# A change to a kernel

A Trainium2 kernel in Tile. Each change is traced through the code before it is run; then its result is given, and at the end why.

## The inputs

From the reference program:

~~~python
D_MODEL = 1024
BATCH = 1
SEQ = 1024
DEPTH = 1
DEC_BATCH = 8
DEC_SEQ = 4
PAST_LEN = 8192
PAGE_SIZE = 128
HEAD_DIM = 64
N_HEADS_A = 8
N_KV_A = 2
N_IDX_HEADS = 8
D_IDX = 64
TOPK_MAX = 256
N_HEADS_B = 8
D_A = N_HEADS_A * HEAD_DIM
D_B = N_HEADS_B * HEAD_DIM
D_MIX = D_A + D_B
D_PLE = 256
N_BUCKETS = 32
MAX_DISTANCE = 128
ROPE_BASE = 10000.0
RET_CHUNK = 128
Q_BLOCK = 128
EPS = 1e-6
SPLIT_SIZES = (D_A, N_KV_A * HEAD_DIM, N_KV_A * HEAD_DIM, N_IDX_HEADS * D_IDX, D_IDX, N_IDX_HEADS, D_A, D_B, D_B, D_B, D_B)
D_IN = D_A + 2 * N_KV_A * HEAD_DIM + N_IDX_HEADS * D_IDX + D_IDX + N_IDX_HEADS + D_A + 4 * D_B
kernel_name = 'hymba_dsa_retention_step'
_drawn_inputs = setup_inputs
def setup_inputs(seed: int = 0) -> dict:
    key = jax.random.key(seed)
    ks = jax.random.split(key, 20)
    f32 = jnp.float32
    n_pages = PAST_LEN // PAGE_SIZE
    n_used = DEC_BATCH * n_pages
    n_pool = n_used + max(1, n_used // 4)
    perm = jax.random.permutation(ks[0], n_pool)[:n_used]
    page_table = perm.reshape(DEC_BATCH, n_pages).astype(jnp.int32)
    nrm = lambda k, shape, s: jax.random.normal(k, shape, f32) * s
    return {
        'x_prompt': nrm(ks[1], (BATCH, SEQ, D_MODEL), 1.0),
        'x_sample': nrm(ks[2], (DEC_BATCH, DEC_SEQ, D_MODEL), 1.0),
        'cache_k': nrm(ks[3], (DEPTH, n_pool, PAGE_SIZE, N_KV_A, HEAD_DIM), 1.0),
        'cache_v': nrm(ks[4], (DEPTH, n_pool, PAGE_SIZE, N_KV_A, HEAD_DIM), 1.0),
        'cache_kidx': nrm(ks[5], (DEPTH, n_pool, PAGE_SIZE, D_IDX), 1.0),
        'state_ret': nrm(ks[6], (DEPTH, DEC_BATCH, N_HEADS_B, HEAD_DIM, HEAD_DIM), 0.5),
        'page_table': page_table,
        'p_prompt': nrm(ks[7], (DEPTH, BATCH, SEQ, D_PLE), 1.0),
        'p_sample': nrm(ks[8], (DEPTH, DEC_BATCH, DEC_SEQ, D_PLE), 1.0),
        'rel_bias': nrm(ks[9], (N_BUCKETS, N_HEADS_A), 0.1),
        'w_in': nrm(ks[10], (DEPTH, D_MODEL, D_IN), D_MODEL ** -0.5),
        'w_out': nrm(ks[11], (DEPTH, D_MIX, D_MODEL), D_MIX ** -0.5),
        'g_pre': 1.0 + nrm(ks[12], (DEPTH, D_MODEL), 0.01),
        'g_post': 1.0 + nrm(ks[13], (DEPTH, D_MODEL), 0.01),
        'w_ple_up': nrm(ks[14], (DEPTH, D_PLE, D_MODEL), D_PLE ** -0.5),
        'w_ple_gate': nrm(ks[15], (DEPTH, D_MODEL, D_MODEL), D_MODEL ** -0.5),
    }
def setup_inputs(seed=0):
    import zlib
    import numpy as np
    out = dict(_drawn_inputs(seed))
    spreads = {}
    factors = {'rel_bias': 8.0, 'g_pre': 3.671, 'g_post': 8.0}
    for name, (base, spread) in spreads.items():
        noise = np.random.default_rng([zlib.crc32(name.encode()), seed]).standard_normal(out[name].shape)
        drawn = base * np.exp(spread * noise) if base else spread * noise
        out[name] = __import__('jax').numpy.asarray(drawn.astype(out[name].dtype))
    for name, factor in factors.items():
        out[name] = (out[name] * factor).astype(out[name].dtype)
    return out
~~~

## The kernel

This version passes the check below. Parts that the changes do not touch are left out, as marked.

~~~python
import math
from contextlib import ExitStack
import numpy as np
import concourse.bass as bass
import concourse.tile as tile
from concourse import mybir
from concourse._compat import with_exitstack
F32 = mybir.dt.float32
F32R = mybir.dt.float32r
BF16 = mybir.dt.bfloat16
I32 = mybir.dt.int32
U16 = mybir.dt.uint16
AF = mybir.ActivationFunctionType
ALU = mybir.AluOpType
AX = mybir.AxisListType
PSUM = bass.MemoryType.PSUM
T = 1024
NTB = 8
NS = 32
# ... lines 20 to 24 left out
TOPK = 256
# ... lines 26 to 34 left out
def _const_table():
# ... lines 36 to 50 left out
    put("slots", np.tile(np.arange(256.0), (128, 1)))
# ... lines 52 to 79 left out
    same = (s[:, None] // 4) == (s[None, :] // 4)
# ... lines 81 to 98 left out
    put("group", (p[:, None] % 32 == p[None, :] % 32) * 1.0)
# ... lines 100 to 105 left out
def tile_step(ctx: ExitStack, tc: tile.TileContext, I, O):
# ... lines 107 to 117 left out
    psum_phase(S=2, b=2, t=2)
    dram = ctx.enter_context(tc.tile_pool(name="dram", bufs=1, space=bass.MemoryType.DRAM))
    cp = ctx.enter_context(pool("cp"))
    kept = {}
    def bank(name, tag="b"):
        if tag in kept.get("tags", ()):
            return kept["pool"].tile([128, 512], F32, tag="s", bufs=1, name=name)
        return psum["pool"].tile([128, 512], F32, tag=tag, bufs=psum["bufs"][tag], name=name)
    def pair(name):
        return psum["pool"].tile([128, 1024], F32, tag="S", bufs=psum["bufs"]["S"], name=name)
    cst = cp.tile([128, CW], F32, name="cst")
    def C(name, rows=128):
        o, w = _CW[name]
        return cst[:rows, o:o + w]
    ident = C("ident")
# ... lines 133 to 155 left out
    def make_toep(tz):
# ... lines 157 to 159 left out
        nc.gpsimd.tensor_copy(rb16, rb[:, None, :].to_broadcast([32, 16, 8]))
        onehot = tz.tile([32, 384], F32, name="onehot")
        nc.sync.dma_start(onehot, I["const"][:32, CW:CW + 384])
        pt = bank("ptz", "t")
# ... lines 164 to 166 left out
        nc.sync.dma_start(toep_d.rearrange("(a r) h c -> (r h) a c", a=8),
                          tw[:, None, :].to_broadcast([128, 8, 384]))
# ... lines 169 to 185 left out
    def rstd_of(ss, rows, scale, name, sp):
        v = sp.tile(list(ss.shape), F32, tag="rs_v", bufs=2, name=f"rv_{name}")
        nc.vector.tensor_scalar(v[:rows], ss[:rows], scale, EPS, op0=ALU.mult, op1=ALU.add)
        y = sp.tile(list(ss.shape), F32, tag="rs_y", bufs=2, name=f"ry_{name}")
        z = sp.tile(list(ss.shape), F32, tag="rs_z", bufs=2, name=f"rz_{name}")
# ... lines 191 to 197 left out
    def proj_b(w, c0, m, consume, groups=(0, 1, 2)):
        hi, lo = w[:2]
        for g in groups:
            pt = bank("pb")
# ... lines 202 to 216 left out
    def mm_s(pt, a, w, n, sp, name, kc=KC):
# ... lines 218 to 221 left out
        t = sp.tile([NS, 256], F32, tag="sumh", bufs=1, name=f"sh_{name}")
# ... lines 223 to 238 left out
    lastidx = lp.tile([128, 8], I32, name="lastidx")
    kidx = lp.tile([128, 16], I32, name="kidx")
    tq = lp.tile([128, NS], F32, name="tq")
    nq = lp.tile([128, NS], F32, name="nq")
    oaT = cp.tile([128, 4, NS], F32, name="oaT")
# ... lines 244 to 247 left out
    def load_pt():
        ptp = lp
        pti = ptp.tile([128, 2, 8], I32, name="pti")
# ... lines 251 to 259 left out
        nc.vector.tensor_scalar(lastidx, lf, 128.0, C("prow"), op0=ALU.mult, op1=ALU.add)
        kf = ptp.tile([128, 8], F32, name="kf")
        nc.vector.tensor_scalar(kf, ptf, 2.0, C("half"), op0=ALU.mult, op1=ALU.add)
        for a in range(2):
            nc.vector.tensor_scalar(kidx[:, a * 8:a * 8 + 8], kf, 2.0, float(a), op0=ALU.mult, op1=ALU.add)
        bi = ptp.tile([128, 2, 8], I32, name="bi")
# ... lines 266 to 330 left out
    def use_kv(g, pt, outs, outp, new):
# ... lines 332 to 334 left out
        tp = bank("kvt", "t")
# ... lines 336 to 364 left out
    def units():
        def triple(w, c0, use):
            for g in range(3):
                proj_b(w, c0, 128, use, (g,))
                yield
        w = [load_w("qa0", wcols((QA, 256))), load_w("qa1", wcols((QA + 256, 256)))]
        loads = [("kava", KA), ("ga0", GA), ("ga1", GA + 256), None]
        for i in range(5):
            for a in range(2):
# ... lines 374 to 376 left out
                yield from triple(w[i], a * 128, use)
# ... lines 378 to 386 left out
    with pool("ix", side="right") as ix:
# ... lines 388 to 390 left out
        def use_ki(g, pt):
# ... lines 392 to 397 left out
            for i in range(0, n, 128):
                tb, rows = g * 3 + i // 128, min(128, n - i)
                tp = bank("kt", "t")
# ... lines 401 to 404 left out
        def index_scores(qb, qis, each=None):
# ... lines 406 to 420 left out
            nc.gpsimd.affine_select(sc[:, qb * 128:], sc[:, qb * 128:], pattern=[[-1, 128]],
                                    compare_op=ALU.is_ge, fill=LOW, base=0, channel_multiplier=1)
# ... lines 423 to 436 left out
        def norm_x(i):
# ... lines 438 to 442 left out
            nc.scalar.activation(junk, xt, AF.Square, accum_out=ss[:rows])
# ... lines 444 to 449 left out
                xin[i + 4] = load_x(i + 4)
        warm = ix.tile([128, 1], F32, name="warm")
        nc.vector.memset(warm, 0.0)
        nc.scalar.activation(warm, warm, AF.Sqrt)
        for i in range(2):
            xin[i] = load_x(i)
        nc.sync.dma_start(gpre, I["g_pre"].to_broadcast([128, D]))
        nc.sync.dma_start(cst[:, :128], I["const"][:, :128])
        xin[2] = load_x(2)
        wki = (ix.tile([128, KC, 72], F32R, name="wkih"),
               ix.tile([128, KC, 72], F32R, name="wkil"))
        raw = score[:, :KC * 72].rearrange("p (k c) -> p k c", c=72)
        nc.sync.dma_start(raw, w_in[:, KI:KI + 72].rearrange("(k p) c -> p k c", p=128))
        nc.gpsimd.tensor_copy(wki[0], raw)
        nc.gpsimd.tensor_tensor(wki[1], raw, wki[0].bitcast(F32), op=ALU.subtract)
        wt = [load_w("qi0", wcols((QI, 256)))]
        def project(g):
            proj_b(wki, 0, 72, use_ki, (g,))
            qis = ix.tile([128, 8, 384], F32R, tag="qis", bufs=2, name=f"qis{g}")
            qiss.append(qis)
            for j in range(4):
                yield
                proj_b(wt[j // 2], (j % 2) * 128, 128,
                       lambda g, pt, j=j: (q_stack(qis[:, 2 * j:2 * j + 2, :], 0.125, g, pt),
                                           q_sample_index(j, pt) if g == 2 else None), (g,))
        qiss = []
        for i in range(3, 6):
            xin[i] = load_x(i)
        for i in range(3):
            norm_x(i)
        wt.append(load_w("qi1", wcols((QI + 256, 256))))
        nc.sync.dma_start(cst[:, 128:], I["const"][:, 128:CW])
        todo = list(range(3, 9))
        def early():
            for ch in "nnnppppp|nnnsppp|":
                if ch == 'n' and todo:
                    norm_x(todo.pop(0))
                elif ch == 'p':
                    next(prj[0], None)
                elif ch == '|':
                    for _ in prj.pop(0):
                        pass
                elif ch == 's':
                    index_scores(2, qiss[0])
        prj = [project(0), project(1)]
        early()
        while prj:
            for _ in prj.pop(0):
                pass
        while todo:
            norm_x(todo.pop(0))
        load_pt()
        make_toep(ix)
        last = project(2)
        pace = [0.0]
        def more():
            pace[0] += 0.2
            while pace[0] >= 1:
                pace[0] -= 1
                next(last, None)
        for qb in (3, 4, 5):
            index_scores(qb, qiss[1], more)
        for _ in last:
            pass
        nc.sync.dma_start(O["kidx_prompt"][0, 0].rearrange("(b p) d -> p b d", p=128), ktok[:, :8, :64])
        nc.sync.dma_start(O["kidx_sample"].rearrange("o b t d -> (o b t) d"), ktok[:NS, 8, :64])
        unit(0)
        for qb in (6, 7):
            index_scores(qb, qiss[2], lambda: unit(0.7))
    bss_ = ExitStack()
    bs = bss_.enter_context(pool("bs", side="right"))
    x16 = mask
# ... lines 522 to 527 stand in the diff
        u16 = score.bitcast(U16).rearrange("p (n two) -> p n two", two=2)
        cnt = bs.tile([128, NB], F32, name="cnt")
        tb_ = bs.tile([128, NB], I32, name="tbits")
        cand = bs.tile([128, NB], I32, name="cand")
        gb = bs.tile([128, NB], I32, name="gb")
        t16 = bs.tile([128, NB], I32, name="t16")
        need = bs.tile([128, NB], F32, name="need")
        c65 = bs.tile([128, NB], F32, name="c65")
        sg = bs.tile([128, NB], F32, name="sg")
        v = bs.tile([128, NB], F32, name="v")
        cf = bs.tile([128, NB], F32, name="cf")
        ge = bs.tile([128, NB], F32, name="ge")
        V = nc.vector
        def count(src, thr, op, scale=None):
            for j, o, n in lens[::-1]:
                t = thr if isinstance(thr, float) else thr[:, j:j + 1]
                if scale and j >= NB - NA:
                    js = bs.tile([128, 2 * T], BF16, tag="rk", bufs=1, name="js")
                    nc.scalar.activation(js[:, :n], src[:, o:o + n], AF.Sign, bias=t, scale=-scale,
                                         accum_out=cnt[:, j:j + 1])
                    continue
                jk = bs.tile([128, T], BF16, tag="jk", bufs=1, name="jk")
                V.tensor_scalar(jk[:, :n], src[:, o:o + n], t, None, op0=op, op1=ALU.add,
                                accum_out=cnt[:, j:j + 1])
            if scale:
                a = slice(NB - NA, NB)
                V.scalar_tensor_tensor(cnt[:, a], cnt[:, a], -0.5, C("halfn")[:, a], op0=ALU.mult, op1=ALU.add)
        for j, o, n in lens:
            V.tensor_copy(x16[:, o:o + n], s16[:, o:o + n, 1])
        yield
        count(x16, 0.0, ALU.is_ge)
        V.tensor_scalar(tb_, cnt, float(TOPK), -1.0, op0=ALU.is_lt, op1=ALU.mult)
        V.tensor_scalar(c65, cnt, float(TOPK), 65535.0, op0=ALU.is_lt, op1=ALU.mult)
        V.tensor_scalar(sg, cnt, float(TOPK), -2.0, op0=ALU.is_lt, op1=ALU.mult)
        V.tensor_scalar(sg, sg, 1.0, None, op0=ALU.add)
        yield
        V.tensor_scalar(cand, tb_, 1 << 30, None, op0=ALU.bitwise_xor)
        for bit in range(30, 15, -1):
            count(x16, cand.bitcast(F32), ALU.is_ge, 1.0 + 2.0 ** -10)
            V.tensor_scalar(gb, cnt, float(TOPK), float(1 << bit), op0=ALU.is_lt, op1=ALU.mult)
            if bit > 16:
                V.scalar_tensor_tensor(cand, gb, 1 << (bit - 1), cand, op0=ALU.bitwise_xor, op1=ALU.bitwise_xor)
            else:
                V.tensor_tensor(tb_, cand, gb, op=ALU.bitwise_xor)
            yield
        V.tensor_scalar(t16, tb_, 16, 16, op0=ALU.arith_shift_right, op1=ALU.arith_shift_left)
        tf = t16.bitcast(F32)
        count(x16, tf, ALU.is_gt)
        V.tensor_scalar(need, cnt, -1.0, float(TOPK), op0=ALU.mult, op1=ALU.add)
        yield
        for j, o, n in lens:
            jj = slice(j, j + 1)
            lw = bs.tile([128, T], U16, tag="eq", bufs=1, name="lw")
            V.tensor_scalar(lw[:, :n], u16[:, o:o + n, 0], c65[:, jj], sg[:, jj],
                            op0=ALU.subtract, op1=ALU.mult)
# ... lines 583 to 597 stand in the diff
        for j, o, n in lens:
            jj = slice(j, j + 1)
            sc = score[:, o:o + n]
            gt = bs.tile([128, T], BF16, tag="jk", bufs=1, name="gt")
            eq = bs.tile([128, T], BF16, tag="eq", bufs=1, name="eq")
            rk = bs.tile([128, T], F32, tag="rk", bufs=1, name="rk")
            V.tensor_scalar(gt[:, :n], sc, tf[:, jj], None, op0=ALU.is_gt, op1=ALU.add,
                            accum_out=cnt[:, jj])
            V.tensor_scalar(need[:, jj], cnt[:, jj], -1.0, float(TOPK), op0=ALU.mult, op1=ALU.add)
            V.tensor_scalar(eq[:, :n], sc, tf[:, jj], None, op0=ALU.is_equal)
            V.tensor_tensor_scan(rk[:, :n], eq[:, :n], eq[:, :n], 0.0, op0=ALU.add, op1=ALU.bypass)
            V.scalar_tensor_tensor(eq[:, :n], rk[:, :n], need[:, jj], eq[:, :n], op0=ALU.is_le, op1=ALU.mult)
# ... lines 610 to 615 stand in the diff
            next(gen, None)
    sx = sxs.enter_context(pool("sx", side="right"))
    wcol = sx.tile([128, 8], F32, name="wcol")
    wst = sx.tile([128, 8, 32], F32, name="wst")
    nc.sync.dma_start(wi_d, wi[:NS, 8, :])
    for a in range(4):
        nc.sync.dma_start(wcol[32 * a:32 * a + 32], bass.AP(tensor=wi_d.tensor, offset=wi_d.offset,
                                                            ap=[[1, 32], [32, 8]]))
    nc.vector.tensor_tensor(wst, wcol[:, :, None].to_broadcast([128, 8, 32]),
                            C("wsel")[:, None, :].to_broadcast([128, 8, 32]), op=ALU.mult)
    pn = bank("pn", "t")
    for h in range(8):
        nc.tensor.matmul(pn[:NS, h * 32:h * 32 + 32], qsn[:, h, :], kis, start=True, stop=True)
    rn = sx.tile([NS, 8, NS], F32, name="rn")
    nc.scalar.activation(rn, pn[:NS, :256].rearrange("p (h k) -> p h k", h=8), AF.Relu)
    nc.vector.tensor_tensor(rn, rn, wi[:NS, 8, :][:, :, None].to_broadcast([NS, 8, NS]), op=ALU.mult)
    nc.vector.tensor_reduce(newsc, rn.rearrange("p h k -> p k h"), axis=AX.X, op=ALU.add)
    nc.vector.tensor_tensor(newsc, newsc, C("nvalid", 32), op=ALU.mult)
    nc.vector.tensor_tensor(newsc, newsc, C("nfill", 32), op=ALU.add)
    pages = I["cache_kidx"][0].rearrange("n (a r) d -> (n a) (r d)", a=4)
    pend = []
    def head_sum(b, rls):
        py = bank("py")
        last_ = nc.tensor.matmul(py[96:128, :], wst[:, b, :], rls[3], start=True, stop=True)
        with tc.issue_after(last_.ins):
            for i in range(3):
                nc.tensor.matmul(py[32 * i:32 * i + 32, :], wst[:, b, :], rls[i], start=True, stop=True)
        ys = sx.tile([128, 512], F32, tag="ys", bufs=2, name="ys")
        nc.scalar.copy(ys, py)
        nc.sync.dma_start(xt_d[b], ys)
        pend.append(lambda: by_key(b, ys))
    def by_key(b, ys):
        pt = bank("pxt", "t")
        for i in range(4):
            nc.tensor.transpose(pt[:, i * 128:(i + 1) * 128], ys[:, i * 128:(i + 1) * 128], ident)
        xe = sx.tile([128, 4, 4, 4, 4], F32, tag="xe", bufs=1, name="xe")
        pv = pt.rearrange("p (r i e) -> p r i e", r=4, i=4)
        for t in range(4):
            nc.vector.tensor_copy(xe[:, t].rearrange("p i r u -> p r i u"), pv[:, :, :, t * 4:t * 4 + 4])
        nc.sync.dma_start(xs_d[:, b * 256:b * 256 + 256], xe.rearrange("p t i r u -> p (t i r u)"))
    def later():
        if pend:
            pend.pop(0)()
    for b in range(8):
        rls = []
        for a in range(2):
            kx = sx.tile([128, 2048], F32, tag="kx", bufs=2, name="kx")
            nc.gpsimd.indirect_dma_start(
                out=kx, out_offset=None, in_=pages,
                in_offset=bass.IndirectOffsetOnAxis(ap=kidx[:, a * 8 + b:a * 8 + b + 1], axis=0))
            for up in range(2):
                pt = pair("ptx")
                kT = sx.tile([128, 1024], F32, tag="kT", bufs=2, name="kT")
                for u2 in range(2):
                    for i in range(4):
                        r2 = up * 8 + i * 2 + u2
                        c0 = u2 * 512 + i * 128
                        nc.tensor.transpose(pt[:, c0:c0 + 128], kx[:, r2 * 128:(r2 + 1) * 128], ident)
                nc.scalar.copy(kT, pt)
                po = bank("pox", "t")
                for u2 in range(2):
                    nc.tensor.matmul(po[u2 * 64:u2 * 64 + 64, :], qbd[:, b, :], kT[:, u2 * 512:u2 * 512 + 512],
                                     start=True, stop=True)
                rl = sx.tile([128, 512], F32, tag="rl", bufs=6, name="rl")
                nc.scalar.activation(rl, po, AF.Relu)
                rls.append(rl)
            later()
            tickb[0] += 1.5
            while tickb[0] >= 1:
                tickb[0] -= 1
                step(bp)
# ... lines 687 to 693 left out
    NX = 2048 + NS
    stk = ExitStack()
    def bisect_sample():
        V = nc.vector
        ss_ = stk.enter_context(pool("sst", side="right"))
        Xt = ss_.tile([128, NX], F32, name="Xt")
        u16 = ss_.tile([128, NX], U16, name="su16")
        jk = ss_.tile([128, NX], BF16, name="sjk")
        lw = jk.bitcast(U16)
# ... lines 703 to 708 left out
        bits = ss_.tile([128, 2], I32, name="sbits")
        nc.sync.dma_start(jk.bitcast(F32)[:, :128], I["const"][:, CW + 384:CW + 512])
        groupr = ss_.tile([128, 128], F32R, name="groupr")
        nc.gpsimd.tensor_copy(groupr, jk.bitcast(F32)[:, :128])
        group = groupr.bitcast(F32)
        cand, gb = (bits[:, i:i + 1] for i in range(2))
        sm = ss_.tile([128, 11], F32, name="ssm")
        cnt, sg, ng, c65, tu, v, need, te, k1, k2, bias = (sm[:, i:i + 1] for i in range(11))
        sgn = ss_.tile([128, 4], F32R, name="sgn")
        ct = cand.bitcast(F32)
        q1 = slice(0, NS)
        def count(thr, op):
            V.tensor_scalar(jk, Xt, thr, None, op0=op, op1=ALU.add, accum_out=cnt)
            t = bank("stot", "t")[:, 0:1]
            nc.tensor.matmul(t, group, cnt, start=True, stop=True)
            return t
        def signs(src, bias, j):
            with nc.allow_low_precision(reason="whole numbers up to NX"):
                nc.scalar.activation(jk, src, AF.Sign, bias=bias, accum_out=sgn[:, j:j + 1])
        def totals():
            t = bank("stot", "t")[:, 0:4]
            nc.tensor.matmul(t, groupr, sgn, start=True, stop=True)
            return t
        def search(src, k, mid):
            s = float(1 << 14)
            b = None
            V.memset(mid, 2 * s - 0.5)
            pre = ss_.tile([128, 4], F32, tag="pre", bufs=2, name="pre")
            for j in range(2):
                nc.gpsimd.memset(pre[:, j:j + 1], 0.5 - (3 - 2 * j) * s)
            for r in range(8):
                if r:
                    b = pre[:, 2:4]
                    for j in range(2):
                        nc.scalar.activation(b[:, j:j + 1], up, AF.Identity, bias=pre[:, j:j + 1], scale=-2.0 * s)
                        signs(src, b[:, j:j + 1], j)
                    if r < 7:
                        pre = ss_.tile([128, 4], F32, tag="pre", bufs=2, name="pre")
                        for j in range(2):
                            nc.gpsimd.tensor_scalar(pre[:, j:j + 1], b[:, j:j + 1], 0.75 * s * (1 - 2 * j), None,
                                                    op0=ALU.add)
                else:
                    for j in range(2):
                        signs(src, pre[:, j:j + 1], j)
                    p0, pre = pre, ss_.tile([128, 4], F32, tag="pre", bufs=2, name="pre")
                    for j in range(2):
                        nc.gpsimd.tensor_scalar(pre[:, j:j + 1], p0[:, j:j + 1], 0.75 * s * (1 - 2 * j), None,
                                                op0=ALU.add)
                c2 = ss_.tile([128, 5], F32, tag="c2", bufs=2, name="c2")
                part = -float(NX)
                for j, c, w in ((0, 0, 704), (1, 704, 688), (2, 1392, 688)):
                    jv = ss_.tile([128, 704], BF16, tag="jv", bufs=1, name="jv")
                    V.tensor_scalar(jv[:, :w], src[:, c:c + w], mid, None, op0=ALU.is_ge, op1=ALU.add,
                                    accum_out=c2[:, j:j + 1])
                    to = c2[:, 3 + j:4 + j] if j < 2 else sgn[:, 2:3]
                    with nc.allow_low_precision(reason="whole numbers up to NX"):
                        V.tensor_scalar(to, c2[:, j:j + 1], 2.0, part, op0=ALU.mult, op1=ALU.add)
                    part = to
                t = totals()
                st = ss_.tile([128, 4], F32, tag="st4", bufs=2, name="st4")
                up = st[:, 3:4]
                nc.scalar.activation(st[:, 0:3], t[:, 0:3], AF.Sign, bias=k, accum_out=up)
                V.scalar_tensor_tensor(mid, up, s / 2, mid, op0=ALU.mult, op1=ALU.add)
                s /= 4
                yield
        hi16 = Xt.bitcast(U16).rearrange("p (n two) -> p n two", two=2)
        V.memset(sgn.bitcast(F32), 0.0)
        V.memset(k1, float(4 * NX - 2 * TOPK + 1))
        V.tensor_scalar(lw, hi16[:, :, 1], float(1 << 15), float((1 << 15) - 1), op0=ALU.is_ge, op1=ALU.mult)
        V.scalar_tensor_tensor(u16, lw, 1 << 15, hi16[:, :, 1], op0=ALU.bitwise_xor, op1=ALU.bitwise_xor)
        yield
        yield from search(u16, k1, tu)
# ... lines 781 to 787 stand in the diff
        V.tensor_scalar(lw, hi16[:, :, 0], c65, sg, op0=ALU.subtract, op1=ALU.mult)
        V.scalar_tensor_tensor(u16, u16, tu, lw, op0=ALU.is_equal, op1=ALU.mult)
# ... lines 790 to 796 stand in the diff
        V.tensor_scalar(cand, cand, 16, None, op0=ALU.logical_shift_left)
        V.tensor_tensor(cand, cand, gb, op=ALU.bitwise_xor)
        tot = count(ct, ALU.is_gt)
        V.tensor_scalar(need, tot, -1.0, float(TOPK), op0=ALU.mult, op1=ALU.add)
        V.tensor_scalar(jk[:, :2048], Xt[:, :2048], ct, None, op0=ALU.is_equal, op1=ALU.add, accum_out=cnt)
        tot = bank("stot", "t")[:, 0:1]
        nc.tensor.matmul(tot, group, cnt, start=True, stop=True)
        V.tensor_copy(te, tot)
        tf = ct[q1]
        need, te = need[q1], te[q1]
        for src, dst in ((tf, tq), (need, nq)):
            t = bank("tbc", "t")
            nc.tensor.transpose(t[:, :NS], src.to_broadcast([NS, 128]), ident[:NS, :NS])
            V.tensor_copy(dst, t[:, :NS])
        xn = Xt[:NS, 2048:]
        sel, eq, rk = (jk.bitcast(F32)[:NS, i * NS:i * NS + NS] for i in range(3))
        V.tensor_scalar(sel, xn, tf, None, op0=ALU.is_gt)
        V.tensor_scalar(eq, xn, tf, None, op0=ALU.is_equal)
        V.tensor_tensor_scan(rk, eq, eq, te, op0=ALU.add, op1=ALU.bypass)
        V.scalar_tensor_tensor(eq, rk, need, eq, op0=ALU.is_le, op1=ALU.mult)
        V.tensor_tensor(sel, sel, eq, op=ALU.add)
        V.tensor_scalar(sel, sel, -BIG, BIG, op0=ALU.mult, op1=ALU.add)
        nc.sync.dma_start(mnew_d, sel)
        yield
    bss = bisect_sample()
    yb_d = dram.tile([128, 9, 4, 128], F32, name="yb_d")
    cosv = C("cos").rearrange("p (t e) -> p t e", t=9)
    sinv = C("sin").rearrange("p (t e) -> p t e", t=9)
    vsc = C("vsc").rearrange("p (t h) -> p t h", t=9)
    epsn = C("epsn").rearrange("p (t h) -> p t h", t=9)
    gend = C("gend")
    rt_stack = ExitStack()
    rt = rt_stack.enter_context(pool("rt", side="right"))
    sbd = [rt.tile([128, 128], F32, name=f"sbd{i}") for i in range(2)]
    s0 = rt.tile([128, 8, 128], F32, name="s0")
    for t in (*sbd, s0):
        nc.gpsimd.memset(t, 0.0)
    def rope(src, rows, tb, name):
        x = src[:rows, :256].rearrange("p (g j e) -> p g j e", g=4, j=2)
        cb = cosv[:rows, tb, :][:, None, None, :].to_broadcast([rows, 4, 2, 32])
        sb = sinv[:rows, tb, :][:, None, :].to_broadcast([rows, 4, 32])
        t1 = rt.tile([128, 4, 2, 32], F32, tag="rp1", bufs=1, name=f"rp1{name}")
        t2 = rt.tile([128, 4, 2, 32], F32, tag="rp2", bufs=1, name=f"rp2{name}")
        qk = rt.tile([128, 256], F32, tag="qk", bufs=9, name=f"qk{name}")
        nc.vector.tensor_tensor(t1[:rows], x, cb, op=ALU.mult)
        nc.vector.tensor_tensor(t2[:rows, :, 0, :], x[:, :, 1, :], sb, op=ALU.mult)
        nc.vector.tensor_tensor(t2[:rows, :, 1, :], x[:, :, 0, :], sb, op=ALU.mult)
        q4 = qk[:rows].rearrange("p (g j e) -> p g j e", g=4, j=2)
        nc.gpsimd.tensor_tensor(q4[:, :, 0, :], t1[:rows, :, 0, :], t2[:rows, :, 0, :], op=ALU.subtract)
        nc.gpsimd.tensor_tensor(q4[:, :, 1, :], t1[:rows, :, 1, :], t2[:rows, :, 1, :], op=ALU.add)
        return qk
    def take_vg(src, rows, tb, hp, name):
        vv = rt.tile([128, 2, 64], F32, tag="vv", bufs=3, name=f"vv{name}")
        sg = rt.tile([128, 128], F32, tag="sg", bufs=10, name=f"sg{name}")
        for j in range(2):
            nc.scalar.activation(vv[:rows, j, :], src[:rows, j * 64:j * 64 + 64], AF.Copy,
                                 scale=vsc[:rows, tb, 2 * hp + j:2 * hp + j + 1])
        nc.scalar.activation(sg[:rows], src[:rows, 128:256], AF.Silu)
        return vv.rearrange("p h v -> p (h v)"), sg
    def chunk_mm(qk, vv, tb, rows, mask_ap, hp):
        r = bank("ret", "c")
        nc.tensor.transpose(r[:, 0:rows], qk[:rows, 0:128], ident[:rows, :rows])
        nc.tensor.transpose(r[:, 128:128 + rows], qk[:rows, 128:256], ident[:rows, :rows])
        qkT = rt.tile([128, 256], F32, tag="qkT", bufs=2, name="qkT")
        rv = r[:, :256].rearrange("p (a r) -> p a r", a=2)[:, :, :rows]
        qv = qkT.rearrange("p (a r) -> p a r", a=2)[:, :, :rows]
        nc.scalar.copy(qv, rv)
        e = second[:, (tb % 4) * 128:(tb % 4) * 128 + 128]
        sm = rt.tile([128, 2, 128], F32, tag="sm", bufs=2, name="sm")
        for j, sc in enumerate((r[:rows, 256:256 + rows], e[:rows, :rows])):
            js = slice(j * 64, j * 64 + 64)
            nc.tensor.matmul(sc, qkT[js, 128:128 + rows], qkT[js, 0:rows], start=True, stop=True)
            nc.vector.tensor_tensor(sm[:rows, j, :rows], sc, mask_ap, op=ALU.mult)
        return r, qkT, sm
    def norm_gate(acc, sgs, ntb, rows, tb0, hp):
# ... lines 872 to 891 left out
        for i in range(nh):
            a = acc[:rows, i // 2, (i % 2) * 64:(i % 2) * 64 + 64]
            if i % 4 < 3:
                nc.scalar.activation(a, a, AF.Identity, bias=z_[:, i:i + 1], scale=y_[:, i:i + 1])
# ... lines 896 to 901 left out
    smask = C("smask", 32)
    bmask = C("bmask", 32)
    qmask = C("qmask").rearrange("p (b t) -> p b t", b=8)
    def ret_sample(hp, qk, sh, acc):
# ... lines 906 to 911 left out
        nc.vector.tensor_tensor(qm, qkT[:, None, 0:NS].to_broadcast([128, 8, NS]), qmask, op=ALU.mult)
# ... lines 913 to 921 left out
        d = bank("dst", "c")
        for j in range(2):
            js = slice(j * 64, j * 64 + 64)
            vm = rt.tile([NS, 8, 64], F32, tag="vm", bufs=1, name="vm")
            nc.vector.tensor_tensor(vm, vv[:NS, None, js].to_broadcast([NS, 8, 64]),
                                    bmask[:, :, None].to_broadcast([NS, 8, 64]), op=ALU.mult)
# ... lines 928 to 938 left out
    slots = C("slots")
    slotid = C("slotid")
    low = C("low")
    def gather(dst, idx):
        return nc.gpsimd.indirect_dma_start(out=dst, out_offset=None, in_=kvflat,
                                            in_offset=bass.IndirectOffsetOnAxis(ap=idx, axis=0))
# ... lines 945 to 947 left out
    def sbank(name, tag):
        return bank(name, tag if tag == "s" or tag in psum["bufs"] else "b")
    sel_ = []
    def sample_select():
        V = nc.vector
        p1 = s1.enter_context(pool("s1"))
        idx = p1.tile([128, NS, 2], I32, name="idx")
# ... lines 955 to 960 left out
        X = p2.tile([128, NS, 64], F32, tag="X2", name="X2")
        nc.sync.dma_start(X, xs_d.rearrange("p (q r) -> p q r", r=64))
# ... lines 963 to 969 left out
        V.tensor_copy(wbias[:, 128:].rearrange("p (b t) -> p b t", b=8),
                      wb0[:, 128:][:, None, :].to_broadcast([128, 8, 4]))
        yield
        tqb = tq[:, :, None].to_broadcast([128, NS, 64])
# ... lines 974 to 979 left out
        end, tot, lim, off, tmp = (sm[:, i, :] for i in range(5))
# ... lines 981 to 985 left out
        nc.gpsimd.tensor_copy(slot16, slots)
        V.tensor_tensor(eq, X, tqb, op=ALU.is_equal)
        V.tensor_tensor(sel, X, tqb, op=ALU.is_gt)
        cx = p2.tile([128, NS, 66], F32, tag="X2", name="cx")
        sc = cx[:, :, :64]
        yield
        def prefix(src):
# ... lines 993 to 998 left out
            t = bank("pfx", "t")
# ... lines 1000 to 1003 left out
        V.tensor_tensor(lim, nq, off, op=ALU.subtract)
        V.tensor_tensor(lim, lim, tmp, op=ALU.add)
        yield
        V.tensor_tensor(cx[:, :, :64], sc, lim[:, :, None].to_broadcast([128, NS, 64]), op=ALU.is_le)
        V.tensor_tensor(eq, sc, eq, op=ALU.mult)
        V.tensor_tensor(sel, sel, eq, op=ALU.add)
        nc.sync.dma_start(sel_d.rearrange("p (q r) -> p q r", r=64), sel[126:128])
        yield
        prefix(sel66)
        V.tensor_tensor(lim, off, tmp, op=ALU.subtract)
        V.tensor_tensor(eq, sc, lim[:, :, None].to_broadcast([128, NS, 64]), op=ALU.add)
        for a in range(2):
            V.tensor_copy(eq66[:, :, 64 + a].rearrange("p (b t) -> p b t", t=4),
                          base[:, a, :][:, :, None].to_broadcast([128, 8, 4]))
        yield
        dcx = sel66
        flat = [x.rearrange("p q r -> p (q r)") for x in (eq66, dcx)]
        for c in range(0, NS * 66, 512):
            w = min(512, NS * 66 - c)
            t = bank("pdf", "t")
            nc.tensor.matmul(t[:, :w], dif16, flat[0][:, c:c + w], start=True, stop=True)
            nc.scalar.copy(flat[1][:, c:c + w], t[:, :w])
        yield
        for q3 in range(0, NS, 3):
            nqs = min(3, NS - q3)
            t = bank("psl", "t")
            for i in range(nqs):
                q = q3 + i
                oh = p2.tile([128, 256], BF16, tag="oh", bufs=3, name="oh")
                V.tensor_scalar(oh, slot16, off[:, q:q + 1], None, op0=ALU.is_ge)
# ... lines 1034 to 1038 left out
            V.tensor_tensor(le[:, :nqs], tv[:, :, :, :64],
                            slotid[:, None, :, None].to_broadcast([128, nqs, 2, 64]), op=ALU.is_le)
            row = p2.tile([128, 3, 2], F32, tag="row", bufs=2, name="row")
            lo_ = p2.tile([128, 3, 2, 2], F32, tag="lo", bufs=2, name="lo_")
            V.tensor_copy(lo_[:, :nqs], tv[:, :, :, 64:])
            V.tensor_reduce(row[:, :nqs], le[:, :nqs], axis=AX.X, op=ALU.add)
# ... lines 1045 to 1048 left out
            yield
        for g in range(2):
            gq = slice(16 * g, 16 * g + 16)
            t = bank("pcf", "t")
            t8 = p2.tile([128, 16, 8], F32, tag="t8", bufs=1, name="t8")
            V.tensor_copy(t8, tot[:, gq][:, :, None].to_broadcast([128, 16, 8]))
            nc.tensor.matmul(t[:, :1], t8.rearrange("p q h -> p (q h)"), C("far"), start=True, stop=True)
            cf = p2.tile([128, 1], F32, tag="cf", bufs=1, name="cf")
            V.tensor_copy(cf, t[:, :1])
            V.tensor_scalar(MA[:, g, :256], slots, cf, BIG, op0=ALU.is_ge, op1=ALU.mult)
# ... lines 1059 to 1067 left out
            yield
        s2.close()
    behind = [None]
    def sample_attn():
        V = nc.vector
        W = 384 + NS
        def gathers(p):
            for b in (2 * p, 2 * p + 1):
                for i in range(9):
# ... lines 1077 to 1083 left out
                    yield
        def attend(p):
# ... lines 1086 to 1096 left out
            for j in range(2):
                V.tensor_tensor(qz[:, j], qsb[j][:, None, :].to_broadcast([128, 4, 32]),
                                C("tmask").rearrange("p (u x) -> p u x", u=4), op=ALU.mult)
                for a in range(2):
# ... lines 1101 to 1104 left out
                    yield
# ... lines 1106 to 1109 left out
            yield
# ... lines 1111 to 1119 left out
            yield
            pr = p3.tile([128, W], F32, tag="pr", bufs=1, name="pr")
            ms = p3.tile([128, 4], F32, tag="ms", bufs=1, name="ms")
            V.tensor_tensor_reduce(pr[rr], ls[rr, :W], MA, 1.0, 3.0e38, op0=ALU.add, op1=ALU.min,
                                   accum_out=ms[rr, 0:1])
            nc.scalar.activation(pr[rr], pr[rr], AF.Exp, bias=ms[rr, 0:1], scale=-1.0, accum_out=ms[rr, 1:2])
            V.reciprocal(ms[rr, 2:3], ms[rr, 1:2])
            V.tensor_scalar(pr[rr], pr[rr], ms[rr, 2:3], None, op0=ALU.mult)
            yield
# ... lines 1129 to 1135 left out
            for a in range(2):
                V.tensor_tensor(PT[:, :, a, :].rearrange("p u (b x) -> p u b x", b=2),
                                t[:, a * 64:a * 64 + 64].rearrange("p (b x) -> p b x", b=2)[:, None, :, :]
                                .to_broadcast([128, 4, 2, 32]),
                                C("tmask").rearrange("p (u x) -> p u x", u=4)[:, :, None, :]
                                .to_broadcast([128, 4, 2, 32]), op=ALU.mult)
            nc.scalar.copy(PW, t[:, 128:192])
            V.tensor_copy(PN, t[:NS, 192:256])
            yield
# ... lines 1145 to 1152 left out
            yield
# ... lines 1154 to 1161 left out
            yield
        yield from gathers(0)
        p3 = s3.enter_context(pool("s3"))
        for p in range(4):
            got = gathers(p + 1) if p < 3 else iter(())
            for n, _ in enumerate(got):
                yield
                if n == 3:
                    break
            for _ in attend(p):
                yield
                for _ in range(2):
                    if next(got, got) is None:
                        yield
            for _ in got:
                yield
# ... lines 1178 to 1186 left out
    second = bank("second", "e")
    tri = C("tri")
# ... lines 1189 to 1194 left out
    for hp in range(4):
# ... lines 1196 to 1205 left out
        sh = mm_s(bank("pqk"), xs, wqk, 256, rt, f"qk{hp}")
        wvg = load_w(f"vgb{hp}", wcols((VB + hp * 128, 128), (GB + hp * 128, 128)))
        qks = []
        for tb in range(8):
            pt = bank("pqk")
# ... lines 1211 to 1216 left out
        sh = mm_s(bank("pvg"), xs, wvg, 256, rt, f"vg{hp}")
        if hp < 3:
            wnext = load_w(f"qkb{hp + 1}", wcols((QB + (hp + 1) * 128, 128), (KB + (hp + 1) * 128, 128)))
        for tb in range(8):
            pt = bank("pvg")
# ... lines 1222 to 1273 left out
    at = a1.enter_context(pool("at1", side="right"))
# ... lines 1275 to 1294 left out
    caus = C("caus")
    for qb in range(8):
# ... lines 1297 to 1304 left out
        for kv in range(2):
            near = ap_.tile([128, 4, 256], F32, tag="near", bufs=2, name="near")
            nc.vector.tensor_tensor(near[:, :, 256 - w:], toep[:, 4 * kv:4 * kv + 4, 256 - w:],
                                    mn_src[:, None, :].to_broadcast([128, 4, w]), op=ALU.add)
            sm = ap_.tile([128, 4], F32, tag="sm", bufs=2, name="sm")
            P = []
            for i4 in range(4):
# ... lines 1312 to 1316 left out
                for c in range(0, n, 512):
                    wc = min(512, n - c)
                    s = bank("sa")
# ... lines 1320 to 1322 left out
                    for x0, x1, add in ((c, cut, mask[:, OFF.get(qb, 0) + c:OFF.get(qb, 0) + cut]),
                                        (cut, c + wc, near[:, h - 4 * kv, cut - n + 256:c + wc - n + 256])):
                        if x1 > x0:
                            nc.vector.tensor_tensor_reduce(L[:, x0:x1], s[:, x0 - c:x1 - c], add, 1.0, least,
                                                           op0=ALU.add, op1=ALU.min, accum_out=mn[:, i:i + 1])
                            least, i = mn[:, i:i + 1], i + 1
                behind[0] = nc.scalar.activation(L[:, :n], L[:, :n], AF.Exp, bias=least, scale=-1.0,
                                                 accum_out=sm[:, i4:i4 + 1])
                more(0.4 + n / 1200)
            ob = bank("ob", "o")
            for kb in range(qb + 1):
                tp = bank("ptp", "t")
# ... lines 1335 to 1347 left out
            rb = bank("rb", "t")
            for i4 in range(4):
                o, c2 = i4 // 2, i4 % 2
                nc.tensor.matmul(rb[64 * o:64 * o + 64, c2 * 128:c2 * 128 + 128],
                                 rs[:, i4:i4 + 1].to_broadcast([128, 64]), ident, start=True, stop=True)
# ... lines 1353 to 1374 left out
    def split_T(src, tb, first=None):
        h = mg.tile([128, KC, 128], F32R, tag="yTh", bufs=8, name=f"yTh{tb}")
        l = mg.tile([128, KC, 128], F32R, tag="yTl", bufs=8, name=f"yTl{tb}")
        for a in range(2):
# ... lines 1379 to 1383 left out
            pt = bank("pty", "t")
# ... lines 1385 to 1402 left out
    pt = bank("ptys", "t")
# ... lines 1404 to 1411 left out
    nc.sync.dma_start(gpost, I["g_post"].to_broadcast([128, D]))
    x2sT = mg.tile([128, KC, NS], F32, name="x2sT")
    ssq = mg.tile([128, 9, 4], F32, name="ssq")
    def take_y(tb, cb, src):
        rows = src.shape[0]
        cs = slice(cb * 256, (cb + 1) * 256)
        jk = mg.tile([128, 256], BF16, tag="jk2", bufs=2, name="jk2")
        nc.scalar.activation(jk[:rows], src, AF.Square, accum_out=ssq[:rows, tb, cb:cb + 1])
        nc.vector.tensor_tensor(x2[tb][:rows, cs], src, gpost[:rows, cs], op=ALU.mult)
    def finish_y(tb):
# ... lines 1422 to 1428 left out
        nc.vector.tensor_reduce(ss[:rows], ssq[:rows, tb], axis=AX.X, op=ALU.add)
# ... lines 1430 to 1433 left out
        else:
            for a in range(2):
                pt = bank("ptxs", "t")
# ... lines 1437 to 1457 left out
    for cb in range(4):
        cs = slice(cb * 256, (cb + 1) * 256)
        for tb in (8, *range(8)) if cb else (0, 1, 2, 8, 3, 4, 5, 6, 7):
            pt = bank("po2")
# ... lines 1462 to 1483 left out
    for cb in range(4):
        cur, curu = wg, wu
        cs = slice(cb * 256, (cb + 1) * 256)
        for tb in (8, *range(8)):
            rows = 128 if tb < 8 else NS
            pg, pu = bank("pg"), bank("pu")
# ... lines 1490 to 1515 left out
def _arrays(inputs):
    r = {name: np.ascontiguousarray(inputs[name]) for name in _INS}
    r["cache_kv"] = np.concatenate([inputs[name][0].reshape(-1, 128) for name in ("cache_k", "cache_v")], axis=1)
# ... lines 1519 to 1521 left out
def kernel(**inputs):
    import concourse.bacc as bacc
    from concourse.bass_utils import run_bass_kernel_spmd
    nc = bacc.Bacc("TRN2", target_bir_lowering=False, num_devices=1)
    arrays, I, O = {}, {}, {}
# ... lines 1527 to 1536 left out
~~~

## The check

Each version is built for the chip and then run in the instruction-level simulator with its race detector on. The run must end, and the outputs must be finite and agree with the reference within bounds. A version can fail by a data race, a semaphore race, a deadlock, NaN or inf, wrong values, a read of memory that it has not written, or a refusal by the build. The simulator fills memory that was never written with NaN and refuses most reads of bytes that still belong to an earlier tile. Tile gives a tile its slot at its first write; tiles of one tag take their slots in the order in which the code first writes them, while other ready work may be reordered; a deadlock over slots is found when the kernel is built.

## Change 1, to the kernel above

~~~diff
--- before.py
+++ after.py
@@ -522,6 +522,12 @@
     y16 = mask.bitcast(U16)
     NB = 6
     NA = 2
+    def anywhere(bad, sp, name):
+        t = bank("pfl", "t")
+        nc.tensor.matmul(t[:1, :1], bad, sp_one, start=True, stop=True)
+        fl = sp.tile([1, 1], I32, name=f"fl{name}")
+        nc.vector.tensor_scalar(fl, t[:1, :1], 0.0, None, op0=ALU.is_gt)
+        return nc.vector.value_load(fl)
     def bisect_prompt():
         lens = [(j, OFF[j + 2], (j + 3) * 128) for j in range(NB)]
         s16 = score.bitcast(BF16).rearrange("p (n two) -> p n two", two=2)
@@ -583,15 +589,27 @@
             V.scalar_tensor_tensor(y16[:, o:o + n], x16[:, o:o + n], tf[:, jj], lw[:, :n],
                                    op0=ALU.is_equal, op1=ALU.mult)
             yield
-        V.memset(v, 0.0)
-        V.memset(cf, float(1 << 15))
-        for bit in range(15, -1, -1):
-            count(y16, cf, ALU.is_ge, 1.0 + 2.0 ** -18)
-            V.tensor_tensor(ge, cnt, need, op=ALU.is_ge)
-            V.scalar_tensor_tensor(v, ge, float(1 << bit), v, op0=ALU.mult, op1=ALU.add)
-            if bit:
-                V.tensor_scalar(cf, v, float(1 << (bit - 1)), None, op0=ALU.add)
-            yield
+        top = bs.tile([128, NB, 8], F32, name="top")
+        pick = bs.tile([128, NB, 8], F32, name="pick")
+        for j, o, n in lens[::-1]:
+            V.max(top[:, j], y16[:, o:o + n])
+        V.scalar_tensor_tensor(ge, need, 8.0, top[:, :, 7], op0=ALU.is_gt, op1=ALU.mult)
+        V.tensor_reduce(cf[:, :1], ge, axis=AX.X, op=ALU.max)
+        V.tensor_tensor(pick, C("slots")[:, None, 1:9].to_broadcast([128, NB, 8]),
+                        need[:, :, None].to_broadcast([128, NB, 8]), op=ALU.is_equal)
+        V.tensor_tensor(pick, pick, top, op=ALU.mult)
+        V.tensor_reduce(v, pick, axis=AX.X, op=ALU.add)
+        many = anywhere(cf[:, :1], bs, "p")
+        yield
+        with tc.If(many > 0):
+            V.memset(v, 0.0)
+            V.memset(cf, float(1 << 15))
+            for bit in range(15, -1, -1):
+                count(y16, cf, ALU.is_ge)
+                V.tensor_tensor(ge, cnt, need, op=ALU.is_ge)
+                V.scalar_tensor_tensor(v, ge, float(1 << bit), v, op0=ALU.mult, op1=ALU.add)
+                if bit:
+                    V.tensor_scalar(cf, v, float(1 << (bit - 1)), None, op0=ALU.add)
         V.tensor_copy(gb, v)
         V.tensor_tensor(tb_, tb_, gb, op=ALU.bitwise_xor)
         tf = tb_.bitcast(F32)
@@ -610,6 +628,8 @@
             V.tensor_tensor(gt[:, :n], gt[:, :n], eq[:, :n], op=ALU.add)
             V.tensor_scalar(mask[:, o:o + n], gt[:, :n], -BIG, BIG, op0=ALU.mult, op1=ALU.add)
             yield
+    sp_one = cp.tile([128, 1], F32, name="sp_one")
+    nc.gpsimd.memset(sp_one, 1.0)
     bp = bisect_prompt()
     def step(gen, n=1):
         for _ in range(n):
@@ -781,7 +801,7 @@
         V.tensor_scalar(bias, tu, -1.0, -0.5, op0=ALU.mult, op1=ALU.add)
         signs(u16, bias, 0)
         t = totals()[:, 0:1]
-        V.tensor_scalar(k2, t, float(8 * NX - 2 * TOPK + 1), None, op0=ALU.add)
+        V.tensor_scalar(k2, t, -0.5, float(TOPK - 2 * NX), op0=ALU.mult, op1=ALU.add)
         V.tensor_scalar(ng, tu, float(1 << 15), None, op0=ALU.is_lt)
         V.tensor_scalar(c65, ng, 65535.0, None, op0=ALU.mult)
         V.tensor_scalar(sg, ng, -2.0, 1.0, op0=ALU.mult, op1=ALU.add)
@@ -790,7 +810,43 @@
         V.tensor_scalar(ng, ng, 98303.0, -32768.0, op0=ALU.mult, op1=ALU.add)
         V.scalar_tensor_tensor(tu, tu, sg, ng, op0=ALU.mult, op1=ALU.add)
         yield
-        yield from search(u16, k2, v)
+        top = ss_.tile([128, 8], F32, name="stop8")
+        V.max(top, u16)
+        V.scalar_tensor_tensor(bias, k2, 8.0, top[:, 7:8], op0=ALU.is_gt, op1=ALU.mult)
+        apart = ss_.tile([128, 4, 8], F32, name="apart")
+        nc.gpsimd.memset(apart, 0.0)
+        for i in range(4):
+            V.tensor_copy(apart[32 * i:32 * i + 32, i], top[32 * i:32 * i + 32])
+        t = bank("stot", "t")
+        nc.tensor.matmul(t[:, :32], group, apart.rearrange("p a b -> p (a b)"), start=True, stop=True)
+        many = anywhere(bias, ss_, "s")
+        c32 = ss_.tile([128, 32], F32, name="c32")
+        V.tensor_copy(c32, t[:, :32])
+        yield
+        ge = jk.bitcast(F32)[:, :1024].rearrange("p (a b) -> p a b", a=32)
+        cg = ss_.tile([128, 32], F32, name="scg")
+        V.tensor_tensor(ge, c32[:, None, :].to_broadcast([128, 32, 32]),
+                        c32[:, :, None].to_broadcast([128, 32, 32]), op=ALU.is_ge)
+        V.tensor_reduce(cg, ge, axis=AX.X, op=ALU.add)
+        V.scalar_tensor_tensor(cg, cg, k2, c32, op0=ALU.is_ge, op1=ALU.mult)
+        V.tensor_reduce(v, cg, axis=AX.X, op=ALU.max)
+        yield
+        with tc.If(many > 0):
+            c4 = cg[:NS, :4]
+            lim, cf = te, need
+            V.memset(v, 0.0)
+            V.memset(cf, float(1 << 15))
+            for bit in range(15, -1, -1):
+                V.tensor_scalar(jk, u16, cf, None, op0=ALU.is_ge, op1=ALU.add, accum_out=cnt)
+                for i in range(4):
+                    V.tensor_copy(c4[:, i:i + 1], cnt[32 * i:32 * i + 32])
+                V.tensor_reduce(cnt[q1], c4, axis=AX.X, op=ALU.add)
+                for i in range(1, 4):
+                    V.tensor_copy(cnt[32 * i:32 * i + 32], cnt[q1])
+                V.tensor_tensor(lim, cnt, k2, op=ALU.is_ge)
+                V.scalar_tensor_tensor(v, lim, float(1 << bit), v, op0=ALU.mult, op1=ALU.add)
+                if bit:
+                    V.tensor_scalar(cf, v, float(1 << (bit - 1)), None, op0=ALU.add)
         V.scalar_tensor_tensor(v, v, sg, c65, op0=ALU.mult, op1=ALU.add)
         V.tensor_copy(cand, tu)
         V.tensor_copy(gb, v)
~~~

### Trace

1. The diff, hunk by hunk.
   - (a) New `anywhere`: PSUM bank tag "t", a 1x1 matmul against `sp_one`, an I32 [1,1] tile `fl`, and `nc.vector.value_load`.
   - (b) `bisect_prompt`: 16 low-half counting rounds become `V.max` into `top` [128,6,8], selection through `pick`, and the old rounds under `tc.If(many > 0)`, vector only.
   - (c) `sp_one` [128,1] in `cp`, set by a GpSimd memset.
   - (d) `k2` formula in `bisect_sample`.
   - (e) The second `search` becomes `V.max`, `apart`, a matmul into tag "t", `c32`, a 32x32 ranking in `jk`, and an `If` fallback using `cg`, `te`, `need` as scratch.

2. (a) Who writes `sp_one` before its first read? `nc.gpsimd.memset(sp_one, 1.0)` precedes `bp = bisect_prompt()`, and a generator body starts only at `next`, so the closure name and the bytes both exist. The matmul has K=128, M=1, N=1, both operands F32, and writes `t[:1, :1]` with `start=True`. The vector reads only that written element. `fl` becomes 0 or 1 in I32. Every flag input is nonnegative (at most 65535), so no cancellation can hide a positive one.

3. (b) Does the direct selection equal the old search? The old loop built the largest v with count(y16 >= v) >= need, which is the need-th largest y16. For need = 1, `C("slots")[1:9]` holds 1..8, so index 0 matches and v = top[0]. For need = 5, index 4; for need = 8, index 7. The other products are 0, so the add-reduction returns one exact integer below 2^16. Need is at least 1, because `tf` is the 16-bit threshold at which the strictly greater count falls below 256, and even the shortest row of block 2 has 257 valid keys.

4. Need above 8: `ge = (need > 8) * top[:,:,7]`. If the eighth value is positive, the flag rises and the fallback runs for all six columns. If it is 0, every later value is 0, `pick` matches nothing, and v = 0 is right. When one row raises the flag, the fallback recomputes the others to the same answer, so a global flag costs only time.

5. The fallback by hand: cf = 32768 at bit 15; at bit 8, cf = v + 128 for the next trip; at bit 0 no cf update. `count(y16, cf, ALU.is_ge)` has `scale=None`, so the `AF.Sign` branch and the `halfn` correction are skipped. The body therefore holds vector instructions only, matching the one engine that loaded `many`. Does the removed scale change units? No: `cnt` is a plain count and `need` is a plain count.

6. Written bytes of (b): `top` is filled for j = 5..0 from n = 1024 down to 384 columns, all written by the `lw` loop into y16. `cf[:, :1]` is written by the reduction before the PE reads it; columns 1..5 are read only after `V.memset(cf, ...)` inside the block. `v` is written on both paths. Could that memset overtake the PE read of `cf`? The branch value descends from that matmul through `fl`, so the block cannot start earlier. The `jk` tile inside the block shares its one slot with vector users on either side, in code order.

7. Operands of `V.max`: u16 input in SBUF, F32 output, 8 wide. The Trainium skill describes Max8 as eight comparators, one per slice, and ALU work in fp32; integers up to 65535 convert exactly. Duplicates must stay separate entries in the eight; the skill does not say, though a top-eight operation over elements would list them. This is a residual risk.

8. (d) The ACT signs give +1 for u16 >= tu+1 and -1 otherwise. With G greater elements over four partitions of 2080, t = 2G - 8320. Then -0.5t + 256 - 4160 = -G + 4160 + 256 - 4160 = 256 - G. For G = 250, t = -7820 and k2 = 3910 - 3904 = 6. The new constant gives exactly the remaining rank.

9. (e) Does the matmul gather the right lists? `apart` is zeroed, then `apart[32*i:32*i+32, i]` gets those partitions' eight values. For i = 0 this is partitions 0-31, for i = 3 partitions 96-127. `group` joins equal p%32, so row q receives block i from partition 32i+q plus zeros. Both operands are F32, and the output is 32 columns, inside one bank. Source and destination partitions coincide in each copy.

10. Rank: `ge[a,b] = c32[b] >= c32[a]`, `cg[a]` counts them, and v is the largest c32[a] with cg >= k2. For values 9,7,7,3 and k2 = 3: cg = 1,3,3,4 gives v = 7, right. If k2 <= 8, the union of four top-eights contains the answer. If k2 > 8 and no partition's eighth is positive, all nonzero values are present, and a rank past them is 0. Otherwise the flag fires. `jk.bitcast(F32)` has 1040 columns, enough for 1024; its `lw` contents were consumed by the preceding u16 instruction.

11. PSUM slots: `stot` is still to be read when `anywhere` requests `pfl`, both requested as "t". With two buffers this fits. With one, would it lock? `c32`'s copy depends only on the `stot` matmul, not on `fl`, so it can be scheduled and release the slot; no cycle appears. The phase layouts around the later stepping are partly left out, but the sample search already requests "t", and the prompt's visible phase has t=2.

12. Sample fallback: `cnt` from u16, four copies to `c4` (32 rows from partitions 0, 32, 64, 96), a reduction into `cnt[q1]`, then copies back. All are single-input vector operations with 32-aligned starts; the two-input `V.tensor_tensor(lim, cnt, k2)` starts both at quadrant 0, so the hang clause in the Trainium skill's VectorE page has no first instruction here. `te` and `need` are rewritten later before their own use. `cnt` is read inside only after its write.

13. Conversion afterwards: `search` used to end on an integer (32767.5 plus half-steps), so `V.scalar_tensor_tensor(v, v, sg, c65, ...)` receives the same kind of value. New space is under 1 KiB per partition.

14. The forecast is a pass. The riskiest access is the vector's conditional rewrite of `cf` and `v` after the PE flag read; `many = anywhere(cf[:, :1], bs, "p")` orders it by data. What stays open is builder acceptance of `V.max` on u16 and of the branch, neither shown to fail by a printed line.

Verdict before the run: it passes the check (chance of passing: 71 in 100).

### Result

The version passed the check. It also gave the right result on a Trainium2 chip.

## Why change 1 passed

A near version failed with a data race:

~~~text
PsumBankConflict: PSUM bank conflict (core 0): PE WRITE(stot_4350) and the earlier PE WRITE(stot_4350) both use PSUM bank 0, partitions 0-31, and nothing orders them: the earlier instruction is PE instruction #2065 and engine PE is only synchronized with PE instructions through #2048. PSUM collision: two Tensor Engine matmuls from different row tiles (stationary operands at SBUF partitions 0 and 32, tiling mode 32x128) write the same PSUM bank quadrant (partitions 0-127 and 0-127) without ordering. The PE array runs different row tiles of one tiling mode concurrently; on trn2 this is NRT error 1004 (PSUM_COLLISION) at 4 or more fp32 columns per matmul and silently wrong sums at 1-2 columns.
[cut]
~~~

From that version to this one:

~~~diff
--- before.py
+++ after.py
@@ -814,8 +814,10 @@
         V.max(top, u16)
         V.scalar_tensor_tensor(bias, k2, 8.0, top[:, 7:8], op0=ALU.is_gt, op1=ALU.mult)
+        apart = ss_.tile([128, 4, 8], F32, name="apart")
+        nc.gpsimd.memset(apart, 0.0)
+        for i in range(4):
+            V.tensor_copy(apart[32 * i:32 * i + 32, i], top[32 * i:32 * i + 32])
         t = bank("stot", "t")
-        for i in range(4):
-            nc.tensor.matmul(t[:, 8 * i:8 * i + 8], group[32 * i:32 * i + 32, :], top[32 * i:32 * i + 32, :],
-                             start=True, stop=True)
+        nc.tensor.matmul(t[:, :32], group, apart.rearrange("p a b -> p (a b)"), start=True, stop=True)
         many = anywhere(bias, ss_, "s")
         c32 = ss_.tile([128, 32], F32, name="c32")
~~~

The likeliest place for this to break is the gathering of four top-eight lists into one PSUM tile. The near version issued four matmuls with operands `group[32 * i:32 * i + 32, :]` and `top[32 * i:32 * i + 32, :]`. Each has K=32 and a stationary operand that starts at its own partition (0, 32, 64 or 96), so each runs on its own row tile. All four write partitions 0-127 of the one bank behind `stot`, in disjoint ranges of eight columns. The message names stationary partitions 0 and 32, which are i=0 and i=1.

The deciding rule is in both the message and the Trainium skill's TensorE and PSUM material: different row tiles of one tiling mode run concurrently and may not write the same bank quadrant unordered. Disjoint columns do not help. At eight columns per matmul the message predicts error 1004.

This version first places each list in its own block with `V.tensor_copy(apart[32 * i:32 * i + 32, i], top[32 * i:32 * i + 32])`, over a zeroed tile. It then issues a single `nc.tensor.matmul(t[:, :32], group, apart.rearrange("p a b -> p (a b)"), start=True, stop=True)` with K=128. One instruction over all rows leaves no second row tile to collide, and the zeros make the sum equal the gather.

The trace in hindsight. Step 9 decided the gather's values and saw 32 columns "inside one bank", but it never named the row-tile collision that the single K=128 matmul avoids; step 14 ranked the rewrite of `cf` and `v` as riskiest instead. The recounted numbers hold: t = -7820 gives k2 = 6, 1040 columns cover 1024, and new space is about 0.8 KiB. Step 11 rested on a left-out phase layout and a guess about scheduling with one slot. The pass settles that no slot deadlock arises, and that the build accepts `V.max` on u16 and the branch (step 14). The results do not say whether either `tc.If` body was entered, nor whether duplicates at the needed rank (step 7) were met.

To carry over. When per-32-partition data is combined by matmul, check the start partition, K and tiling mode of each: several K=32 matmuls from different row tiles of one tiling mode must not write one PSUM bank quadrant unordered, even in disjoint columns, while one K=128 matmul over a zero-padded operand avoids this.
